# A change to a kernel

A Trainium2 kernel in raw Bass. Each change is traced through the code before it is run; then its result is given, and at the end why.

## The inputs

From the reference program:

~~~python
D_MODEL = 1024
BATCH = 1
SEQ = 1024
DEPTH = 1
ATTN_HEADS = 8
ATTN_HEAD_DIM = 64
ATTN_V_DIM = 2 * ATTN_HEAD_DIM
ATTN_WIDTH = ATTN_HEADS * 2 * ATTN_HEAD_DIM
Q_BLOCK = 128
CONV_WIDTH = 512
CONV_K = 3
POOL_WINDOWS = (2, 4, 8, 16)
POOL_GROUP = 128
POOL_WIDTH = POOL_GROUP * len(POOL_WINDOWS)
N_BRANCH = 3
D_FF = -(-8 * D_MODEL // (3 * 256)) * 256
EPS = 1e-6
OFF_Q = 0
OFF_K = OFF_Q + ATTN_WIDTH
OFF_V = OFF_K + ATTN_WIDTH
OFF_CB = OFF_V + ATTN_WIDTH
OFF_CC = OFF_CB + CONV_WIDTH
OFF_CH = OFF_CC + CONV_WIDTH
OFF_POOL = OFF_CH + CONV_WIDTH
OFF_GATE = OFF_POOL + POOL_WIDTH
IN_COLS = OFF_GATE + N_BRANCH * D_MODEL
kernel_name = "hybrid_diffattn_conv_pool_gated"
_drawn_inputs = setup_inputs
def setup_inputs(seed: int = 0) -> dict:
    key = jax.random.key(seed)
    ks = jax.random.split(key, 24)
    f32 = jnp.float32
    nrm = lambda k, shape, fan_in: jax.random.normal(k, shape, f32) * fan_in ** -0.5
    gain = lambda k, shape: 1.0 + 0.02 * jax.random.normal(k, shape, f32)
    L, D = DEPTH, D_MODEL
    return {
        "x": jax.random.normal(ks[0], (BATCH, SEQ, D), f32),
        "g_pre_mix": gain(ks[1], (L, D)),
        "w_in": nrm(ks[2], (L, D, IN_COLS), D),
        "b_gate": 0.02 * jax.random.normal(ks[3], (L, N_BRANCH * D), f32),
        "lambda_q1": 0.1 * jax.random.normal(ks[4], (L, ATTN_HEAD_DIM), f32),
        "lambda_k1": 0.1 * jax.random.normal(ks[5], (L, ATTN_HEAD_DIM), f32),
        "lambda_q2": 0.1 * jax.random.normal(ks[6], (L, ATTN_HEAD_DIM), f32),
        "lambda_k2": 0.1 * jax.random.normal(ks[7], (L, ATTN_HEAD_DIM), f32),
        "subln_g": gain(ks[8], (L, ATTN_V_DIM)),
        "w_attn_proj": nrm(ks[9], (L, ATTN_WIDTH, D), ATTN_WIDTH),
        "conv_w": nrm(ks[10], (L, CONV_K, CONV_WIDTH), CONV_K),
        "w_conv_proj": nrm(ks[11], (L, CONV_WIDTH, D), CONV_WIDTH),
        "pool_w": nrm(ks[12], (L, len(POOL_WINDOWS), POOL_GROUP, POOL_GROUP), POOL_GROUP),
        "pool_scale": 1.0 + 0.1 * jax.random.normal(ks[13], (L, POOL_WIDTH), f32),
        "w_pool_proj": nrm(ks[14], (L, POOL_WIDTH, D), POOL_WIDTH),
        "w_out": nrm(ks[15], (L, D, D), D),
        "g_post_mix": gain(ks[16], (L, D)),
        "g_pre_ffn": gain(ks[17], (L, D)),
        "w_gate_up": nrm(ks[18], (L, D, 2 * D_FF), D),
        "w_down": nrm(ks[19], (L, D_FF, D), D_FF),
        "g_post_ffn": gain(ks[20], (L, D)),
    }
def setup_inputs(seed=0):
    import zlib
    import numpy as np
    out = dict(_drawn_inputs(seed))
    spreads = {}
    factors = {'b_gate': 8.0,
     'lambda_k1': 4.161,
     'lambda_q2': 4.429,
     'subln_g': 6.254,
     'g_post_mix': 3.472,
     'g_pre_ffn': 3.462,
     'g_post_ffn': 18.538,
     'pool_scale': 2.692}
    for name, (base, spread) in spreads.items():
        noise = np.random.default_rng([zlib.crc32(name.encode()), seed]).standard_normal(out[name].shape)
        drawn = base * np.exp(spread * noise) if base else spread * noise
        out[name] = __import__('jax').numpy.asarray(drawn.astype(out[name].dtype))
    for name, factor in factors.items():
        out[name] = (out[name] * factor).astype(out[name].dtype)
    return out
~~~

## The kernel

This version passes the check below. Parts that the changes do not touch are left out, as marked.

~~~python
import math
from contextlib import ExitStack, contextmanager
import concourse.bass as bass
from concourse import mybir
F32 = mybir.dt.float32
F32R = mybir.dt.float32r
ALU = mybir.AluOpType
ACT = mybir.ActivationFunctionType
AX_X = mybir.AxisListType.X
P = 128
HALF = 512
EPS = 1e-6
MASKED = -1e30
WINDOWS = (2, 4, 8, 16)
HH, LL = 0, 1
PASSES = ((HH, HH), (HH, LL), (LL, HH))
class Count:
    def __init__(self):
        self.first, self.step, self.turn = 0, 0, 0
    def at(self, plus=0):
        v = self.first + plus
        return self.turn * self.step + v if self.step else v
    def slot(self, ring, plus=0):
        assert self.step % ring == 0
        return (self.first + plus) % ring
    def rounds(self, ring, plus=0):
        v = (self.first + plus) // ring
        return self.turn * (self.step // ring) + v if self.step else v
    def next(self, by=1):
        self.first += by
@contextmanager
def turns(eng, n, advance):
    before = {c: c.first for c in advance}
    with eng.Fori(0, n) as turn:
        for c, step in advance.items():
            c.step, c.turn = step, turn
        yield turn
        for c, step in advance.items():
            assert c.first - before[c] == step, (c.first - before[c], step)
            c.first, c.step, c.turn = before[c] + n * step, 0, 0
def wait_for(eng, sem, value):
    if not isinstance(value, int) or value > 0:
        eng.wait_ge(sem, value)
def wait_apart(eng, passed, sem, value):
    wait_for(eng, sem, value)
    if not isinstance(value, int):
        eng.sem_inc(passed, 1)
def build(nc, x, g_pre_mix, w_in, b_gate, lambda_q1, lambda_k1, lambda_q2, lambda_k2, subln_g,
          w_attn_proj, conv_w, w_conv_proj, pool_w, pool_scale, w_pool_proj, w_out, g_post_mix,
          g_pre_ffn, w_gate_up, w_down, g_post_ffn, out):
    _, S, D = x.shape
    HD = lambda_q1.shape[1]
    HV = 2 * HD
    HEADS = w_attn_proj.shape[1] // HV
    CW = conv_w.shape[2]
    CT = CW // P
    KT = D // P
    TT = S // P
# ... lines 59 to 62 left out
    assert S == D == 2 * HALF and KT == TT == HEADS == 8 and HV == P and CT == len(WINDOWS) == 4 and FC == 11
    OFF_Q, OFF_K, OFF_V = 0, D, 2 * D
    OFF_CB = 3 * D
# ... lines 66 to 74 left out
    with ctx:
        def sem(name):
            return ctx.enter_context(nc.semaphore(name))
# ... lines 78 to 81 left out
        RF = R2 + 65536
        RRAW = RF + 32768
# ... lines 84 to 88 left out
        def at(name, shape, dt, offset):
            return nc.alloc_sbuf_tensor_at(name, shape, dt, offset=offset)
# ... lines 91 to 96 left out
        w_o = at("w_o", [P, 2, KT, D], F32R, R2)
# ... lines 98 to 100 left out
        w_d = at("w_d", [P, 2, 2, 2, D], F32R, R2)
        ff_sum = at("ff_sum", [P, TT, D], F32, R2 + 32768)
        w_v = at("w_v", [P, 2, KT, D], F32R, R2)
        qt = at("qt", [P, 2, 2, S], F32R, R2)
        kt = at("kt", [P, 2, 2, S], F32R, R2 + 16384)
        vh = at("vh", [P, 2, 2, TT, HV], F32R, R2 + 32768)
        pt = at("pt", [P, 2, 2, TT, P], F32R, R2 + 49152)
        ya = at("ya", [P, 2, HEADS, S], F32R, R2)
# ... lines 109 to 120 left out
        x_pair = [at(f"x_pair{b}", [P, KT, 2 * P], F32, RF + 16384 + 8192 * b) for b in range(2)]
        x_b1 = at("x_b1", [P, HALF], F32, RF)
        x_a1 = at("x_a1", [P, HALF], F32, RF + 2048)
        x_a2 = at("x_a2", [P, HALF], F32, RF + 4096)
        conv_in = at("conv_in", [P, 2, 2 + S], F32, RF + 6144)
        stage = at("stage", [P, 2, S], F32, RM)
        x_raw = {name: at(f"x_raw_{name}", [P, 4, P], F32, RM + 8192 + 2048 * j)
                 for j, name in enumerate(("T1", "T2", "T3", "T4"))}
# ... lines 129 to 139 stand in the diff
        u_row = at("u_row", [P, 2, HV], F32, RF + 28672 + 2048)
        merged = at("merged", [P, KT, S], F32, RF)
        T_SLOTS = ("T3", "B11", "B21", "T2", "T4", "B22", "T1")
        t_op = {name: at(f"t_op_{name}", [P, 2, 4, P], F32R, RF + 4096 * j if j < 6 else RT)
                for j, name in enumerate(T_SLOTS)}
        pair = [at(f"pair{b}", [P, KT, 2 * P], F32, (RF + 24576, RRAW)[b]) for b in range(2)]
        raw_down = at("raw_down", [P, 2, 1024], F32, RF + 24576)
# ... lines 147 to 158 left out
        g_post_mix_b = at("g_post_mix_b", [P, D], F32, RM)
        g_pre_ffn_b = at("g_pre_ffn_b", [P, D], F32, RM + 4096)
        x1 = at("x1", [P, 2, D], F32, RM + 8192)
        row = at("row", [P, D], F32, RT)
        silu = at("silu", [P, S], F32, RM)
        hf_raw = at("hf_raw", [P, S], F32, RM + 4096)
        g_post_ffn_b = at("g_post_ffn_b", [P, D], F32, RM)
# ... lines 166 to 169 left out
        out_t = at("out_t", [P, TT, D], F32, RF)
# ... lines 171 to 177 left out
        g_sub = const("g_sub", [P, HV])
# ... lines 179 to 192 left out
        ps = ctx.enter_context(nc.psum_tensor("ps", [P, 8, 512], F32))
        TB = (4, 5)
# ... lines 195 to 201 stand in the diff
        conv_dram = nc.dram_tensor("conv_scratch", (CW, S), F32).ap()
        u_dram = nc.dram_tensor("u_scratch", (4 * P, S), F32).ap()
        hf_dram = nc.dram_tensor("hf_scratch", (FF, S), F32).ap()
# ... lines 205 to 208 left out
        evacuated = [sem(f"evacuated{i}") for i in range(4)]
# ... lines 210 to 218 left out
        squared, rstd_ready, rows_ready = sem("squared"), sem("rstd_ready"), sem("rows_ready")
        sp_passed, act_passed, pool_passed = sem("sp_passed"), sem("act_passed"), sem("pool_passed")
# ... lines 221 to 227 stand in the diff
        u_lo_ready, u_ready = sem("u_lo_ready"), sem("u_ready")
        pv_done, o_squared, o_scaled, y_ready = sem("pv_done"), sem("o_squared"), sem("o_scaled"), sem("y_ready")
        y_stored = [sem(f"y_stored{i}") for i in range(2)]
# ... lines 231 to 276 left out
        for j in (0, 2):
            XQ += [("U", OFF_POOL + j * P, j * P), ("G", OFF_GATE + D + j * P, D + j * P)]
        XQ += [("G", OFF_GATE + D + j * P, D + j * P) for j in (4, 6, 8, 10)]
# ... lines 280 to 288 left out
        def part_of(buf, c, half, pad=0):
# ... lines 290 to 304 left out
        def wait_evacuated(eng, g, plus=0):
            eng.wait_ge(evacuated[g.slot(4, plus)], g.rounds(4, plus + 4))
        block = ctx.enter_context(nc.Block())
        @block.sync
        def _(sp):
            n = Count()
            def load(src, cols=P):
                slot = n.slot(2)
                wait_apart(sp, sp_passed, w_lo, n.at(-1))
# ... lines 314 to 316 left out
                sp.dma_start(dst, src).then_inc(raw_landed[slot], 16)
                n.next()
            def tile_of(w, first, cols=P):
                return w[0].rearrange("(k p) c -> p k c", p=P)[:, :, bass.ds(first, cols)]
            def v_tile(m):
                k, c = v_part(m)
                return w_in[0, 0:D, OFF_V + c.start:OFF_V + c.stop].rearrange("(k p) c -> p k c", p=P)[:, k, :]
            for m in range(KT):
                sp.dma_start(first_tile(m).rearrange("p (k c) -> p k c", c=HALF), v_tile(m))\
                    .then_inc(first_landed[m], 16)
                if m == 3:
                    sp.dma_start(x_tile[:, 1, :], x[0, P:2 * P, :]).then_inc(x_first[1], 16)
# ... lines 329 to 332 left out
            with turns(sp, (HEADS - 2) // 2, {n: 4}) as it:
                for j in range(2):
                    load(tile_of(w_in, it * (2 * P) + (OFF_K + P * (2 + j))))
                    load(tile_of(w_in, it * (2 * P) + (OFF_Q + P * (2 + j))))
            for j in range(6):
# ... lines 338 to 344 stand in the diff
                    sp.wait_ge(xt_lo, 7 * (q - 1))
                sp.dma_start(x_pair[q % 2][:, :, :], tile_of(w_in, col, 2 * P)).then_inc(x_pair_landed[q % 2], 16)
            sp.wait_ge(x_products, made(NQ - 1, "P1"))
            for j in range(4, 8):
                load(tile_of(w_in, OFF_GATE + 2 * D + P * j))
            for m in range(KT):
# ... lines 351 to 353 left out
                if m == 5:
                    for b in range(4):
                        sp.wait_ge(conv_stored[b], 16 * 2)
# ... lines 357 to 368 left out
            quad = Count()
            def load_pair(b, first, col):
                if not first:
                    wait_apart(sp, sp_passed, t_lo, quad.at(-1) * 7)
                sp.dma_start(pair[b][:, :, :], tile_of(w_gate_up, col, 2 * P)).then_inc(pair_landed[b], 16)
                quad.next()
            sp.wait_ge(m_lo, TT)
# ... lines 376 to 378 left out
            sp.wait_ge(w_lo, n.at())
            load_pair(1, True, 2 * P + FF)
            with turns(sp, FC - 2, {quad: 2}) as it:
                load_pair(0, False, it * (2 * P) + 4 * P)
                load_pair(1, False, it * (2 * P) + (4 * P + FF))
            def load_down(src):
                slot = n.slot(2)
                wait_apart(sp, sp_passed, w_lo, n.at(-1))
                sp.dma_start(raw_down[:, slot, :], src).then_inc(raw_landed[slot], 16)
                n.next()
            stored = Count()
            def down_chunk(c):
                for f in range(2):
                    load_down(w_down[0, bass.ds(c * (2 * P) + P * f, P), :])
                for b in range(4):
                    wait_apart(sp, sp_passed, hf_stored[b], stored.at(1) * 16)
                stored.next()
                for f in range(2):
                    load_down(hf_dram[bass.ds(c * (2 * P) + P * f, P), :])
            sp.wait_ge(t_lo, 7 * (QUADS - 1))
            for f in range(2):
                load_down(w_down[0, P * f:P * (f + 1), :])
            sp.wait_ge(first_stored, 32)
            for f in range(2):
                load_down(hf_dram[P * f:P * (f + 1), :])
            with turns(sp, FC - 1, {n: 4, stored: 1}) as it:
                down_chunk(it + 1)
            for i in range(TT):
                sp.wait_ge(out_ready, i + 1)
                sp.dma_start(out[0, P * i:P * (i + 1), :], out_t[:, i, :]).then_inc(out_stored, 16)
            sp.wait_ge(out_stored, 16 * TT)
        @block.gpsimd
        def _(pool):
            x_h = x[0]
            step, g = Count(), Count()
            def did(ins):
                ins.then_inc(pool_step, 1)
                step.next()
                pool.wait_ge(pool_step, step.at())
            def rstd_of(b, kind):
                pool.wait_ge(half_ready, 1)
                did(pool.tensor_scalar(rstd[:, b, kind:kind + 1], ssq[:, b, kind:kind + 1], 1.0 / D, EPS,
# ... lines 421 to 428 left out
                pool.dma_start(lam_in[:, n, :], lam[0, :].partition_broadcast(P)).then_inc(lam_landed, 16)
            pool.dma_start(g_sub[:, :], subln_g[0, :].partition_broadcast(P)).then_inc(lam_landed, 16)
# ... lines 431 to 438 stand in the diff
                wait_for(pool, rows_ready, i - 1)
                rstd_of(i % 2, 0)
# ... lines 441 to 449 left out
            for c in range(2):
                did(pool.memset(mask[:, c, :], 0.0))
                pool.affine_select(out=mask[:, c, :], in_=mask[:, c, :], compare_op=ALU.is_ge, fill=MASKED,
                                   base=0, pattern=[[-1, P]], channel_multiplier=1).then_inc(mask_ready, 1)
# ... lines 454 to 466 stand in the diff
                pool.dma_start(conv_k[:, k, :], conv_w[0, k].rearrange("(c p) -> p c", p=P),
                               allow_slow_non_contiguous=True).then_inc(small_landed, 16)
            pool.dma_start(scale_p[:, :], pool_scale[0].rearrange("(c p) -> p c", p=P),
                           allow_slow_non_contiguous=True).then_inc(small_landed, 16)
            t, heads_in, heads_out = Count(), Count(), Count()
            pool.sem_inc(y_free, 2)
            def norm(i):
                b = i % 2
                pool.wait_ge(o_squared, t.at(1))
                wait_apart(pool, pool_passed, y_ready, t.at(-1))
                did(pool.tensor_scalar(o_scale[:, b:b + 1], o_ssq[:, b:b + 1], 1.0 / HV, EPS, ALU.mult, ALU.add))
# ... lines 478 to 481 left out
            def store_y(par, h):
                pool.wait_ge(tr_free[1], heads_out.at(1) * (TT + TT // 2) + TT)
                pool.dma_start(y_dram[bass.ds(h, 1)].rearrange("a p c -> (a p) c"),
# ... lines 485 to 497 stand in the diff
                        pool.wait_ge(y_stored[1 - par], heads_out.rounds(2, 1) * 16)
                        pool.sem_inc(y_free, 1)
            head(0, 0, first=True)
            with turns(pool, (HEADS - 2) // 2, {t: 16, step: 32, heads_in: 2, heads_out: 2}) as it:
                head(1, it * 2 + 1)
                head(0, it * 2 + 2)
            head(1, HEADS - 1, last=True)
            norm(6)
            norm(7)
            store_y(1, HEADS - 1)
            def xn_whole(dst, kh, half):
                s = slice(HALF * half, HALF * (half + 1))
                pool.tensor_tensor(dst, xn[:, HH, 4 * kh:4 * kh + 4, s].bitcast(F32),
                                   xn[:, LL, 4 * kh:4 * kh + 4, s].bitcast(F32), ALU.add).then_inc(xs_added, 1)
            pool.wait_ge(gates_first, 2)
            pool.wait_ge(pv_done, HEADS * TT)
# ... lines 514 to 518 left out
            for m in (2, 3):
                for half in range(2):
                    gi = 2 * TT + 2 * (m - 2) + half
                    pool.wait_ge(evacuated[gi % 4], gi // 4 + 1)
# ... lines 523 to 525 left out
            pool.tensor_tensor(s_raw[4][:, LL], s_raw[4][:, HH], s_raw[2][:, LL], ALU.subtract).then_inc(xs_added, 1)
            for m in (4, 5):
                for half in range(2):
                    gi = 2 * TT + 2 * (m - 2) + half
                    pool.wait_ge(evacuated[gi % 4], gi // 4 + 1)
# ... lines 531 to 557 left out
            def gate_used(n):
                gi = G_ATTN + 2 * n + 1 + 2 * min(max(n - 2, 0), 4) if n < KT else G_CONV + 2 * (n - KT) + 1
                pool.wait_ge(evacuated[gi % 4], gi // 4 + 1)
            pool.wait_ge(x_products, 7 * NQ)
            for h in range(HEADS):
# ... lines 563 to 566 left out
            for j in range(4):
                for half in range(2):
                    gi = G_TAIL + 2 * j + half
                    pool.wait_ge(evacuated[gi % 4], gi // 4 + 1)
                pool.dma_start(gate_dram[2 * D + P * (4 + j):2 * D + P * (5 + j), :], stage[:, j % 2, :])\
# ... lines 572 to 598 left out
            tile = Count()
            def residual(b, i, last=False):
                wait_apart(pool, pool_passed, squared, tile.at(TT + 1))
                rstd_of(b, 1)
                pool.wait_ge(x1_ready, tile.at(1))
                pool.dma_start(x1_dram[bass.ds(i * P, P), :], x1[:, b, :]).then_inc(x1_stored[b], 16)
                wait_apart(pool, pool_passed, x1_squared, tile.at(1))
                rstd_of(b, 2)
                if not last:
                    pool.wait_ge(x1_stored[b], tile.rounds(2, 2) * 16)
                    pool.wait_ge(hn_rows, tile.at(1))
                    pool.dma_start(x1[:, b, :], x_h[bass.ds((i + 2) * P, P), :]).then_inc(x_landed[b], 16)
                tile.next()
            with turns(pool, (TT - 2) // 2, {tile: 2, step: 4}) as it:
# ... lines 613 to 617 left out
            pool.wait_ge(tr_free[0], TT + HEADS * TT + 4)
            pool.wait_ge(tr_free[1], TT + HEADS * (TT + TT // 2) + 4)
            def whole(dst, kh, half):
                s = slice(HALF * half, HALF * (half + 1))
                pool.tensor_tensor(dst, hn[:, HH, 4 * kh:4 * kh + 4, s].bitcast(F32),
                                   hn[:, LL, 4 * kh:4 * kh + 4, s].bitcast(F32), ALU.add).then_inc(s_added, 1)
            whole(s_raw[2][:, HH], 0, 0)
            whole(s_raw[4][:, HH], 1, 0)
            pool.wait_ge(tr_free[1], TT + HEADS * (TT + TT // 2) + TT)
# ... lines 627 to 629 left out
            pool.tensor_tensor(s_raw[4][:, LL], s_raw[4][:, HH], s_raw[2][:, LL], ALU.subtract).then_inc(s_added, 1)
# ... lines 631 to 635 left out
            hidden = Count()
            with turns(pool, FC - 1, {hidden: 4}) as it:
                for c, half in ((0, 0), (0, 1), (1, 1), (1, 0)):
                    wait_apart(pool, pool_passed, hidden_ready, hidden.at(1))
                    pool.dma_start(hf_dram[bass.ds(it * (2 * P) + (2 * P + P * c), P), HALF * half:HALF * (half + 1)],
# ... lines 641 to 652 left out
        def _(act):
            n, r, g, p = Count(), Count(), Count(), Count()
            tr = [Count(), Count()]
            junk = ps[:, 6:8, :].rearrange("p a b -> p (a b)")
            def copy(dst, src, **kw):
                return act.activation(dst, src, ACT.Copy, **kw)
            def split(dst, elems=1024, cols=0, free=None):
                slot = n.slot(2)
                act.wait_ge(raw_landed[slot], n.rounds(2, 2 - KT) * 16)
# ... lines 662 to 664 left out
                copy(dst, src.rearrange("p (k c) -> p k c", c=cols) if cols else src).then_inc(w_hi, 1)
# ... lines 666 to 671 left out
            def transposed_hi(b, dst, blocks=4):
                wait_apart(act, act_passed, tr_done[b], tr[b].at(1))
                copy(dst, ps[:, TB[b], 0:P * blocks].rearrange("p (k t) -> p k t", t=P)).then_inc(tr_hi, 1)
                tr[b].next()
# ... lines 676 to 690 left out
            for m in range(KT):
                k, c = v_part(m)
                act.wait_ge(first_landed[m], 16)
                copy(w_v[:, HH, k, c], first_tile(m).rearrange("p (k c) -> p k c", c=HALF)).then_inc(w_hi, 1)
# ... lines 695 to 699 left out
            for i in range(TT):
# ... lines 701 to 706 left out
                if i == 3:
                    act.wait_ge(lam_dots, 2)
# ... lines 709 to 718 stand in the diff
                     scale=(1.0, HD ** -0.5)[which]).then_inc(proj_hi, 1)
                p.next()
            def raw_gates(which, half):
                act.wait_ge(proj_done, p.at(1))
                copy(gates_raw[:, which, HALF * half:HALF * (half + 1)], ps[:, PROJ_BANK, :]).then_inc(proj_lo, 1)
                p.next()
            def first_gates():
                act.wait_ge(diff_ready, HEADS * TT)
# ... lines 727 to 731 left out
            def sigmoid_half(dst, bias_col):
                wait_apart(act, act_passed, groups_done, g.at(1))
                act.activation(dst, ps[:, g.slot(4), :], ACT.Sigmoid, bias=bias_col)\
                    .then_inc(evacuated[g.slot(4)], 1)
# ... lines 736 to 739 left out
            def tokens(buf, m):
                return lambda half: buf[:, bass.ds(m, 1), HALF * half:HALF * (half + 1)]\
# ... lines 742 to 750 left out
            def take_u_lo(i):
                act.wait_ge(pv_done, t.at(-1))
                wait_for(act, u_ready, t.at(-2))
                copy(u_lo[:, :], ps[:, U_BANK, HV:2 * HV]).then_inc(u_lo_ready, 1)
# ... lines 755 to 761 left out
            def y_hi(par, i):
                if i == 0:
# ... lines 764 to 774 stand in the diff
                    before = (i - 1) % TT
                    for b in range(before // 4 + 1):
# ... lines 777 to 782 left out
                    split_ring((proj_done, p.at()))
                    first_gates()
# ... lines 785 to 792 stand in the diff
                        else:
                            proj_hi_of(1 - par, i // 4, i // 2 % 2)
# ... lines 795 to 798 left out
                if lag < 3 and not (first and i < 2):
                    square_o((i - 2) % TT)
# ... lines 801 to 813 stand in the diff
            for i in range(TT):
                step_of(1, i, last=True)
# ... lines 816 to 826 left out
            pr, sums_n = Count(), Count()
            def x_hi_of(name, q, summed=False):
# ... lines 829 to 834 left out
                copy(x_op[name][:, HH], src).then_inc(xt_hi, 1)
            def x_s_hi(kept):
                copy(s_op[kept][:, HH], s_raw[kept][:, LL]).then_inc(xs_hi, 1)
            def x_copy(dst, bank):
                copy(dst[:, :], ps[:, bank, :]).then_inc(x_copied, 1)
# ... lines 840 to 843 left out
            def direct_part(q):
# ... lines 845 to 856 left out
                else:
                    done = copy(part, src)
# ... lines 859 to 899 left out
            act.wait_ge(y_stored[0], 16 * HEADS // 2)
# ... lines 901 to 939 left out
            for m in range(KT):
# ... lines 941 to 943 left out
                if m < 4:
                    act.wait_ge(d_ready, 2 * m + 2)
                    copy(yp[:, HH, m, :], d_raw[:, :]).then_inc(d_hi, 1)
# ... lines 947 to 957 left out
            def merged_hi(i, newer=0):
                wait_apart(act, act_passed, groups_done, g.at(-newer))
                copy(ring[:, r.slot(2), HH, :].rearrange("p (k t) -> p k t", t=P),
                     merged[:, :, bass.ds(i * P, P)]).then_inc(m_hi, 1)
# ... lines 962 to 992 left out
            def silu_half(half):
                act.wait_ge(groups_done, g.at(1))
                act.activation(silu[:, HALF * half:HALF * (half + 1)], ps[:, g.slot(4), :], ACT.Silu)\
                    .then_inc(evacuated[g.slot(4)], 1)
# ... lines 997 to 999 left out
            def t_hi_of(name, b, summed=False):
# ... lines 1001 to 1006 left out
                copy(t_op[name][:, HH], src).then_inc(t_hi, 1)
            def bank_copy(dst, bank):
                copy(dst[:, :], ps[:, bank, :]).then_inc(copied, 1)
# ... lines 1010 to 1012 left out
            def ff_quad(kind, first=False, last=False):
# ... lines 1014 to 1028 left out
                if not last:
                    t_hi_of("T3", 1 - kind, True)
                    act.wait_ge(pair_landed[1 - kind], quad.rounds(2, 3) * 16)
# ... lines 1032 to 1057 left out
            def split_down(dst, free=None):
                slot = n.slot(2)
                act.wait_ge(raw_landed[slot], n.rounds(2, 2 - KT) * 16)
# ... lines 1061 to 1063 left out
                copy(dst, src if len(dst.shape) == 2 else src.rearrange("p (a c) -> p a c", a=2)).then_inc(w_hi, 1)
                n.next()
            def s_hi_of(kept):
                copy(s_op[kept][:, HH], s_raw[kept][:, LL]).then_inc(s_hi, 1)
# ... lines 1068 to 1096 left out
            with turns(act, FC - 3, {pr: 14, quad: 2, chunk: 1, sums_n: 8}):
# ... lines 1098 to 1108 left out
            with turns(act, (FC - 3) // 2, {n: 8, g: 4 * TT}):
# ... lines 1110 to 1122 left out
        def _(dve):
            n, r, g, p = Count(), Count(), Count(), Count()
            tr = [Count(), Count()]
            trs, step = Count(), Count()
            def did(ins):
                ins.then_inc(dve_step, 1)
                step.next()
                dve.wait_ge(dve_step, step.at())
            def lo(dst, src, hi):
                return dve.tensor_tensor(dst, src, hi.bitcast(F32), ALU.subtract)
            def split(buf, elems=1024, cols=0):
# ... lines 1134 to 1136 left out
                lo(buf(LL), src.rearrange("p (k c) -> p k c", c=cols) if cols else src, buf(HH)).then_inc(w_lo, 1)
# ... lines 1138 to 1142 left out
            def transposed_lo(b, buf, blocks=4):
                dve.wait_ge(tr_hi, trs.at(1))
                lo(buf(LL), ps[:, TB[b], 0:P * blocks].rearrange("p (k t) -> p k t", t=P), buf(HH))\
                    .then_inc(tr_free[b], 1)
                trs.next()
# ... lines 1148 to 1155 left out
            for m in range(KT):
                k, c = v_part(m)
                dve.wait_ge(w_hi, n.at(1))
                lo(w_v[:, LL, k, c], first_tile(m).rearrange("p (k c) -> p k c", c=HALF), w_v[:, HH, k, c])\
# ... lines 1160 to 1168 left out
            for i in range(TT):
# ... lines 1170 to 1182 left out
                if i == 4:
                    dve.wait_ge(lam_exps, 1)
# ... lines 1185 to 1191 stand in the diff
                buf, s = (kt, qt)[which], slice(HALF * half, HALF * (half + 1))
                dve.scalar_tensor_tensor(buf[:, par, LL, s], ps[:, proj_bank(first, half), :], (1.0, HD ** -0.5)[which],
# ... lines 1194 to 1204 stand in the diff
                did(dve.reciprocal(rsums[:, s, :], sums[:, s, :]))
                did(dve.tensor_scalar(d_scale[:, b:b + 1], sums[:, s, 0:1], rsums[:, s, 1:2], neg_lam[:, :],
# ... lines 1207 to 1222 left out
            def sum_u(i):
                dve.wait_ge(u_lo_ready, t.at(-1))
                dve.tensor_tensor(u_row[:, i % 2, :], ps[:, U_BANK, 0:HV], u_lo[:, :], ALU.add).then_inc(u_ready, 1)
            def y_lo(par, i):
                transposed_lo(1, lambda s: y_out[:, par, s, P * i:P * (i + 1)].rearrange("p (k t) -> p k t", t=P), 1)
            def step_of(par, i, lag=0, first=False, last=False):
# ... lines 1229 to 1241 left out
                if lag == 1:
                    split_next()
# ... lines 1244 to 1251 stand in the diff
                    sum_u((i - 2) % TT)
                if not (first and i < 4):
                    y_lo(par if i >= 4 else 1 - par, (i - 4) % TT)
# ... lines 1255 to 1268 stand in the diff
            for i in range(TT):
                step_of(1, i, last=True)
# ... lines 1271 to 1276 left out
            sums_n, t_n = Count(), Count()
# ... lines 1278 to 1287 left out
            def x_lo_of(name, q):
                dve.wait_ge(xt_hi, t_n.at(1))
                src = x_raw[name][:, :, :] if name in x_raw else corner(x_pair[q % 2], name)
                lo(x_op[name][:, LL], src, x_op[name][:, HH]).then_inc(xt_lo, 1)
                t_n.next()
            def x_s_lo(kept, n_hi):
                dve.wait_ge(xs_hi, n_hi)
                lo(s_op[kept][:, LL], s_raw[kept][:, LL], s_op[kept][:, HH]).then_inc(xs_lo, 1)
# ... lines 1296 to 1364 left out
            dve.wait_ge(pv_done, HEADS * TT)
            did(dve.tensor_tensor(s_raw[1][:, LL], xn[:, HH, 0:4, HALF:S].bitcast(F32),
                                  xn[:, LL, 0:4, HALF:S].bitcast(F32), ALU.add))
            split_next()
            dve.wait_ge(xs_added, 1)
            dve.tensor_tensor(s_raw[3][:, LL], s_raw[2][:, HH], s_raw[1][:, LL], ALU.subtract).then_inc(xs_summed, 1)
            dve.wait_ge(xs_summed, 1)
            dve.wait_ge(xs_added, 2)
            dve.tensor_tensor(s_raw[1][:, LL], s_raw[1][:, LL], s_raw[1][:, HH], ALU.add).then_inc(xs_summed, 1)
            x_s_lo(3, 1)
            dve.wait_ge(xs_summed, 2)
            dve.tensor_tensor(s_raw[2][:, LL], s_raw[1][:, LL], s_raw[2][:, HH], ALU.subtract).then_inc(xs_summed, 1)
            dve.wait_ge(x_pair_landed[0], 16)
            dve.wait_ge(y_stored[1], 16 * HEADS // 2)
# ... lines 1379 to 1420 left out
            def pool_out(c):
                for half in range(2):
                    dve.wait_ge(yp_hi, 2 * c + half + 1)
                    s = slice(HALF * half, HALF * (half + 1))
                    dve.scalar_tensor_tensor(yp[:, LL, c, s], ps[:, g.slot(4), :], scale_p[:, c:c + 1],
                                             yp[:, HH, c, s].bitcast(F32), ALU.mult, ALU.subtract)\
                        .then_inc(evacuated[g.slot(4)], 1)
# ... lines 1428 to 1431 left out
            for m in range(KT):
# ... lines 1433 to 1440 left out
                for half in range(2):
                    dve.wait_ge(groups_done, g.at(1))
                    s = slice(HALF * half, HALF * (half + 1))
                    dve.tensor_tensor(merged[:, m, s], gate[:, s], ps[:, g.slot(4), :], ALU.mult)\
                        .then_inc(evacuated[g.slot(4)], 1)
                    g.next()
                if m < 4:
                    dve.wait_ge(d_hi, m + 1)
                    lo(yp[:, LL, m, :], d_raw[:, :], yp[:, HH, m, :]).then_inc(d_lo, 1)
# ... lines 1450 to 1457 left out
            for j in range(KT):
# ... lines 1459 to 1461 left out
                for turn, (m1, half) in enumerate(order):
# ... lines 1463 to 1470 left out
                    dve.tensor_tensor(gated[:, turn % 2, :], gate[:, s], ps[:, g.slot(4), :], ALU.mult)\
                        .then_inc(evacuated[g.slot(4)], 1)
# ... lines 1473 to 1481 left out
            def residual(b, i, first=False, last=False):
# ... lines 1483 to 1487 left out
                for half in range(2):
                    s = slice(HALF * half, HALF * (half + 1))
                    dve.scalar_tensor_tensor(row[:, s], ps[:, g.slot(4), :], rstd[:, b, 1:2], g_post_mix_b[:, s],
                                             ALU.mult, ALU.mult).then_inc(evacuated[g.slot(4)], 1)
# ... lines 1492 to 1494 left out
                dve.wait_ge(x_landed[b], tile.rounds(2, TT) * 16)
# ... lines 1496 to 1514 left out
            def hidden(half, newer):
# ... lines 1516 to 1518 left out
                dve.tensor_tensor(hf_raw[:, s], silu[:, s], ps[:, g.slot(4), :], ALU.mult)\
                    .then_inc(evacuated[g.slot(4)], 1)
# ... lines 1521 to 1532 left out
            def t_lo_of(name, b):
                dve.wait_ge(t_hi, t_n.at(1))
                src = t_raw[name][:, :, :] if name in t_raw else corner(pair[b], name)
                lo(t_op[name][:, LL], src, t_op[name][:, HH]).then_inc(t_lo, 1)
# ... lines 1537 to 1555 left out
            def ff_quad(kind, first=False, last=False):
                alpha, beta, gamma = BANKS[kind]
                t_lo_of("T1", kind)
                if not last:
                    dve.wait_ge(pair_landed[1 - kind], quad.rounds(2, 3) * 16)
# ... lines 1561 to 1601 left out
            def s_lo_of(kept, n_hi):
                dve.wait_ge(s_hi, n_hi)
                lo(s_op[kept][:, LL], s_raw[kept][:, LL], s_op[kept][:, HH]).then_inc(s_lo, 1)
            g.next()
            dve.wait_ge(groups_done, G_FFN)
            dve.wait_ge(tr_free[0], TT + HEADS * TT + TT)
# ... lines 1608 to 1610 left out
            dve.tensor_tensor(s_raw[3][:, LL], s_raw[2][:, HH], s_raw[1][:, LL], ALU.subtract).then_inc(s_summed, 1)
            dve.wait_ge(s_summed, 1)
            dve.wait_ge(s_added, 3)
            dve.tensor_tensor(s_raw[1][:, LL], s_raw[1][:, LL], s_raw[1][:, HH], ALU.add).then_inc(s_summed, 1)
# ... lines 1615 to 1617 left out
            dve.tensor_tensor(s_raw[2][:, LL], s_raw[1][:, LL], s_raw[2][:, HH], ALU.subtract).then_inc(s_summed, 1)
# ... lines 1619 to 1657 left out
            def add_down(par, first=False):
                for i in range(TT):
                    for half in range(2):
# ... lines 1661 to 1666 left out
                        done.then_inc(evacuated[g.slot(4)], 1)
# ... lines 1668 to 1684 left out
            for i in range(TT):
                for half in range(2):
                    dve.wait_ge(groups_done, g.at(1))
                    f = ff_sum[:, i, HALF * half:HALF * (half + 1)]
                    dve.tensor_tensor(f, f, ps[:, g.slot(4), :], ALU.add).then_inc(evacuated[g.slot(4)], 1)
# ... lines 1690 to 1697 left out
        def _(pe):
            n, r, g, p = Count(), Count(), Count(), Count()
            tr = [Count(), Count()]
# ... lines 1701 to 1716 left out
            def transpose_rows(b, src, blocks=4):
                wait_for(pe, tr_free[b], tr[b].at())
# ... lines 1719 to 1721 left out
                tr[b].next()
# ... lines 1723 to 1755 left out
            t = Count()
            heads_v = Count()
# ... lines 1758 to 1783 left out
            def diff_transposed(i):
                pe.wait_ge(diff_ready, t.at())
                for b in range(i // 4 + 1):
                    blocks = min(4, i + 1 - 4 * b)
# ... lines 1788 to 1794 stand in the diff
                wait_for(pe, u_ready, t.at(-2))
                for k in range(i + 1):
                    pe.matmul(ps[:, U_BANK, 0:2 * HV], pt[:, i % 2, HH, k, :], vh[:, par, :, k, :],
                              start=k == 0, stop=k == i, skip_group_check=True)
                    last = pe.matmul(ps[:, U_BANK, 0:HV], pt[:, i % 2, LL, k, :], vh[:, par, HH, k, :],
                                     start=False, stop=k == i, skip_group_check=True)
                last.then_inc(pv_done, 1)
# ... lines 1802 to 1804 left out
            def step_of(par, i, lag=0, first=False, last=False):
# ... lines 1806 to 1816 left out
                if lag == 1:
                    pe.wait_ge(exp_done, 2 * HEADS * TT)
# ... lines 1819 to 1833 left out
            with turns(pe, (HEADS - 2) // 2, {n: 4, p: 8, t: 16, tr[0]: 16, tr[1]: 24, heads_v: 2}):
# ... lines 1835 to 1839 left out
            r.next(2 * HEADS + 2)
# ... lines 1841 to 1851 left out
            def x_product(bank, name, block, opens=False):
                for k in range(4):
                    for a, b in PASSES:
                        last = pe.matmul(ps[:, bank, :], x_op[name][:, a, k, :], block(b, k),
                                         start=opens and (k, a, b) == (0, HH, HH),
                                         stop=(k, a, b) == (3, LL, HH), skip_group_check=True)
# ... lines 1858 to 1889 left out
            for b in range(2):
                pe.wait_ge(tr_free[b], tr[b].at())
# ... lines 1892 to 1907 left out
            pe.wait_ge(y_landed, 16 * HEADS)
# ... lines 1909 to 1949 left out
            for b in range(2):
                pe.wait_ge(tr_free[b], tr[b].at())
# ... lines 1952 to 2060 left out
~~~

## The check

Each version is built for the chip and then run in the instruction-level simulator with its race detector on. The run must end, and the outputs must be finite and agree with the reference within bounds. A version can fail by a data race, a semaphore race, a deadlock, NaN or inf, wrong values, a read of memory that it has not written, or a refusal by the build. The simulator fills memory that was never written with NaN and refuses most reads of bytes that still belong to an earlier tile.

## Change 1, to the kernel above

~~~diff
--- before.py
+++ after.py
@@ -129,11 +129,10 @@
         x_tile = at("x_tile", [P, 2, D], F32, RF)
         xs_tile = at("xs_tile", [P, 2, D], F32, RF + 8192)
         g_pre_mix_b = at("g_pre_mix_b", [P, D], F32, RF + 16384)
-        v_out = at("v_out", [P, 2, 2, HALF], F32, RF + 20480)
+        v_out = at("v_out", [P, 2, 2, HALF], F32R, RF + 20480)
         e_t = at("e_t", [P, 2, 2, S], F32, RF)
         diff = at("diff", [P, 2, S], F32, RF + 16384)
         gates_raw = at("gates_raw", [P, 2, S], F32, R2 + 16384)
-        v_raw = at("v_raw", [P, TT, HV], F32, RF + 24576)
         y_row = at("y_row", [P, 2, HV], F32, RF + 28672)
         junk_o = at("junk_o", [P, HV], F32, RF + 28672 + 1024)
         u_lo = at("u_lo", [P, HV], F32, RF + 28672 + 1536)
@@ -195,7 +194,7 @@
         U_BANK, PROJ_BANK = 6, 7
         def proj_bank(first, part):
             return (U_BANK, PROJ_BANK)[part % 2] if first else PROJ_BANK
-        v_dram = nc.dram_tensor("v_scratch", (S, D), F32).ap()
+        v_dram = nc.dram_tensor("v_scratch", (2, S, D), F32).ap()
         y_dram = nc.dram_tensor("y_scratch", (HEADS, P, 2 * S), F32).ap()
         x1_dram = nc.dram_tensor("x1_scratch", (S, D), F32).ap()
         gate_dram = nc.dram_tensor("gate_scratch", (3 * D, S), F32).ap()
@@ -221,7 +220,8 @@
         pool_step, dve_step = sem("pool_step"), sem("dve_step")
         v_stored = [sem(f"v_stored{i}") for i in range(4)]
         lam_dots, lam_exps = sem("lam_dots"), sem("lam_exps")
-        v_landed, v_hi, v_lo = sem("v_landed"), sem("v_hi"), sem("v_lo")
+        v_landed = [sem(f"v_landed{i}") for i in range(2)]
+        v_high = sem("v_high")
         proj_done, proj_hi, proj_lo = sem("proj_done"), sem("proj_hi"), sem("proj_lo")
         scores_done, max_ready, exp_done = sem("scores_done"), sem("max_ready"), sem("exp_done")
         diff_ready = sem("diff_ready")
@@ -338,7 +338,8 @@
                 load(tile_of(w_in, OFF_GATE + P * j))
             for q, (kind, col, _) in enumerate(XQ):
                 if q < 2:
-                    sp.wait_ge(v_lo, HEADS)
+                    for b in range(2):
+                        sp.wait_ge(v_landed[b], 32 * HEADS // 2)
                     sp.wait_ge(tr_free[0], TT + HEADS * TT)
                     sp.wait_ge(tr_free[1], TT + HEADS * (TT + TT // 2))
                 else:
@@ -431,8 +432,9 @@
             def store_v(i):
                 for half in range(2):
                     wait_evacuated(pool, g)
-                    pool.dma_start(v_dram[P * i:P * (i + 1), HALF * half:HALF * (half + 1)], v_out[:, i % 2, half, :])\
-                        .then_inc(v_stored[2 * (i % 2) + half], 16)
+                    for a in range(2):
+                        pool.dma_start(v_dram[a, P * i:P * (i + 1), HALF * half:HALF * (half + 1)],
+                                       v_out[:, a, half, :].bitcast(F32)).then_inc(v_stored[2 * a + half], 16)
                     g.next()
             for i in range(TT):
                 pool.wait_ge(squared, i + 1)
@@ -454,13 +456,14 @@
                 pool.wait_ge(mask_ready, c + 1)
             store_v(TT - 2)
             store_v(TT - 1)
-            def load_v(h):
-                pool.dma_start(v_raw[:, :, :],
-                               v_dram.rearrange("(t p) c -> p t c", p=P)[:, :, bass.ds(h * HV, HV)])\
-                    .then_inc(v_landed, 16)
+            def load_v(par, h):
+                for a in range(2):
+                    pool.dma_start(vh[:, par, a].bitcast(F32),
+                                   v_dram[a].rearrange("(t p) c -> p t c", p=P)[:, :, bass.ds(h * HV, HV)])\
+                        .then_inc(v_landed[par], 16)
             for b in range(4):
-                pool.wait_ge(v_stored[b], 16 * TT // 2)
-            load_v(0)
+                pool.wait_ge(v_stored[b], 16 * TT)
+            load_v(0, 0)
             pool.dma_start(bias_g[:, :], b_gate[0].rearrange("(m p) -> p m", p=P),
                            allow_slow_non_contiguous=True).then_inc(small_landed, 16)
             for k in range(3):
@@ -485,13 +488,13 @@
                                y_out[:, par].rearrange("p s t -> p (s t)").bitcast(F32)).then_inc(y_stored[par], 16)
                 heads_out.next()
             def head(par, h, first=False, last=False):
-                if not last:
-                    pool.wait_ge(v_lo, heads_in.at(1))
-                    load_v(h + 1)
-                    heads_in.next()
                 for i in range(TT):
                     if not (first and i < 2):
                         norm((i - 2) % TT)
+                    if i == 2 and not last:
+                        wait_apart(pool, pool_passed, pv_done, heads_in.at() * TT)
+                        load_v(1 - par, h + 1)
+                        heads_in.next()
                     if i == 5 and not first:
                         store_y(1 - par, h - 1)
                     if i == 7 and not first:
@@ -709,10 +712,11 @@
                     act.activation(lam_exp[:, :], lam_dot[:, :], ACT.Exp).then_inc(lam_exps, 1)
                 for half in range(2):
                     act.wait_ge(groups_done, g.at(1))
-                    wait_for(act, v_stored[2 * (i % 2) + half], 16 * (i // 2))
-                    copy(v_out[:, i % 2, half, :], ps[:, g.slot(4), :]).then_inc(evacuated[g.slot(4)], 1)
+                    for a in range(2):
+                        wait_for(act, v_stored[2 * a + half], 16 * i)
+                    copy(v_out[:, HH, half, :], ps[:, g.slot(4), :]).then_inc(v_high, 1)
                     g.next()
-            t, heads_in, heads_out = Count(), Count(), Count()
+            t, heads_out = Count(), Count()
             def proj_hi_of(par, which, half, first=False):
                 act.wait_ge(proj_done, p.at(1))
                 copy((kt, qt)[which][:, par, HH, HALF * half:HALF * (half + 1)], ps[:, proj_bank(first, half), :],
@@ -764,11 +768,6 @@
                     heads_out.next()
                     act.wait_ge(y_free, heads_out.at())
                 transposed_hi(1, y_out[:, par, HH, P * i:P * (i + 1)].rearrange("p (k t) -> p k t", t=P), 1)
-            def split_v(par):
-                act.wait_ge(v_landed, heads_in.at(1) * 16)
-                wait_for(act, pv_done, heads_in.at(-1) * TT)
-                copy(vh[:, par, HH], v_raw[:, :, :]).then_inc(v_hi, 1)
-                heads_in.next()
             def step_of(par, i, lag=0, first=False, last=False):
                 if lag < 2 and not (first and i < 1):
                     wait_for(act, pv_done, t.at(-2))
@@ -785,8 +784,6 @@
                 if not lag:
                     if i in (2, 6):
                         split_ring((proj_done, p.at()))
-                    if i == 4 and not last:
-                        split_v(1 - par)
                     if i % 2 == 1:
                         if last:
                             raw_gates(i // 4, i // 2 % 2)
@@ -801,13 +798,12 @@
                 t.next()
             for half in range(2):
                 proj_hi_of(0, 0, half, first=True)
-            split_v(0)
             split_ring((proj_done, p.at()))
             for half in range(2):
                 proj_hi_of(0, 1, half, first=True)
             for i in range(TT):
                 step_of(0, i, first=True)
-            with turns(act, (HEADS - 2) // 2, {n: 4, r: 4, p: 8, t: 16, tr[0]: 16, tr[1]: 24, heads_in: 2, heads_out: 2}):
+            with turns(act, (HEADS - 2) // 2, {n: 4, r: 4, p: 8, t: 16, tr[0]: 16, tr[1]: 24, heads_out: 2}):
                 for par in (1, 0):
                     for i in range(TT):
                         step_of(par, i)
@@ -1185,7 +1181,13 @@
                     did(dve.tensor_tensor(neg_lam[:, :], lam_exp[:, 1:2], lam_exp[:, 0:1], ALU.subtract))
                     did(dve.tensor_scalar(neg_lam[:, :], neg_lam[:, :], -LAMBDA_INIT, None, ALU.add))
                     did(dve.tensor_scalar(g_sub[:, :], g_sub[:, :], 1.0 - LAMBDA_INIT, None, ALU.mult))
-                g.next(2)
+                for half in range(2):
+                    dve.wait_ge(v_high, 2 * i + half + 1)
+                    for b in range(2):
+                        wait_for(dve, v_stored[2 * b + half], 16 * i)
+                    lo(v_out[:, LL, half, :], ps[:, g.slot(4), :], v_out[:, HH, half, :])\
+                        .then_inc(evacuated[g.slot(4)], 1)
+                    g.next()
             t = Count()
             def proj_lo_of(par, which, half, first=False):
                 dve.wait_ge(proj_hi, p.at(1))
@@ -1194,11 +1196,6 @@
                                          buf[:, par, HH, s].bitcast(F32), ALU.mult, ALU.subtract)\
                     .then_inc(proj_lo, 1)
                 p.next()
-            heads_in = Count()
-            def split_v(par):
-                dve.wait_ge(v_hi, heads_in.at(1))
-                lo(vh[:, par, LL], v_raw[:, :, :], vh[:, par, HH]).then_inc(v_lo, 1)
-                heads_in.next()
             def difference(i):
                 w, s, b = P * (i + 1), i % 4, i % 2
                 dve.wait_ge(exp_done, t.at(1) * 2)
@@ -1244,8 +1241,6 @@
                 if not lag:
                     if i in (2, 6):
                         split_next()
-                    if i == 4 and not last:
-                        split_v(1 - par)
                     if i % 2 == 1 and not last:
                         proj_lo_of(1 - par, i // 4, i // 2 % 2)
                 if lag < 3 and not (first and i < 2):
@@ -1255,14 +1250,15 @@
                 t.next()
             for half in range(2):
                 proj_lo_of(0, 0, half, first=True)
-            split_v(0)
             split_next()
             for half in range(2):
                 proj_lo_of(0, 1, half, first=True)
             dve.wait_ge(mask_ready, 2)
+            for b in range(4):
+                dve.wait_ge(v_stored[b], 16 * TT)
             for i in range(TT):
                 step_of(0, i, first=True)
-            with turns(dve, (HEADS - 2) // 2, {n: 4, r: 4, p: 8, t: 16, trs: 40, step: 48, heads_in: 2}):
+            with turns(dve, (HEADS - 2) // 2, {n: 4, r: 4, p: 8, t: 16, trs: 40, step: 48}):
                 for par in (1, 0):
                     for i in range(TT):
                         step_of(par, i)
@@ -1788,7 +1784,7 @@
                     transpose_rows(b, diff[:, i % 2, HALF * b:HALF * b + P * blocks], blocks)
             def weighted_values(par, i, newer):
                 if i == 0:
-                    pe.wait_ge(v_lo, heads_v.at(1))
+                    pe.wait_ge(v_landed[par], heads_v.rounds(2, 2) * 32)
                     heads_v.next()
                 for b in range(i // 4 + 1):
                     pe.wait_ge(tr_free[b], tr[b].at(-newer[b]))
~~~

### Trace

1. Inventory of the diff.
- `v_out` becomes F32R, indexed [part, half]; `v_raw` goes.
- `v_dram` gains a leading dimension of 2.
- `v_landed` becomes two semaphores; `v_high` is new; `v_hi` and `v_lo` go.
- SP: the q < 2 gate now waits on `v_landed[b]`.
- Pool: `store_v` issues two DMAs per half. `load_v` writes `vh` directly; inside the heads it is issued at i == 2, except in the last head, after a `pv_done` wait (none in head 0).
- ACT: the V copy writes only the HH part and increments `v_high`; `split_v` goes.
- DVE: it computes the LL part and increments `evacuated`, and waits on `v_stored` before the heads; `split_v` goes.
- PE: `weighted_values` waits on `v_landed[par]`.

2. Byte ranges. `v_out` is 2·2·512·4 = 8192 bytes, RF+20480 to RF+28672, with HH in the first 4096 and LL in the second. `x_tile` and `xs_tile` end at RF+16384, and `g_pre_mix_b` ends at RF+20480. `y_row` starts at RF+28672. The buffer keeps its size and meets no neighbour of its own phase.

3. Can HH of row i be overwritten too early? ACT waits `wait_for(act, v_stored[2 * a + half], 16 * i)` for both a. Each `v_stored[2a+half]` gets 16 per row, so row 0 waits for nothing, row 3 waits for 48 and row 7 for 112. Row i-1's DMAs have then all landed. DVE's read of HH for row i-1 came before `evacuated`, hence before those DMAs. Closed by that wait.

4. Is LL safe? DVE waits `v_high` at 2i+half+1: 1 and 2 for row 0, 15 and 16 for row 7. It then waits the same `v_stored` counts and writes `v_out[:, LL, half]`. The increment of `v_high` is on the ACT copy itself, so the HH read is ordered. Both engines read the bank one after the other, and PE may reuse it only after `evacuated`, now on the later reader. One inc per group remains, and DVE's `g` still advances by 2 per row.

5. Could a `v_stored` wait be met by a later DMA's increments? Row i's DMA follows `wait_evacuated`, which needs DVE's inc, which follows both engines' waits at 16·i. No increment beyond the awaited count is in flight. Totals are 16·8 = 128, and both `pool.wait_ge(v_stored[b], 16 * TT)` and DVE's new wait ask for 128.

6. The tighter store chain is a deadlock question. Formerly row i needed rows up to i-2 stored; now it needs row i-1. The closing calls `store_v(TT - 2)` and `store_v(TT - 1)` suggest that the Pool loop stores row i-2 in its trip i, so row i-1 is stored in trip i+1. That trip first waits `squared` ≥ i+2 and `rows_ready` ≥ i. The second is row i-1 scaled, already done. The first needs ACT to square row i+1 before its V copy of row i. Lines 441 to 449 (Pool) and 701 to 706 (ACT) are left out, so whether ACT squares ahead is not visible. DVE's new `v_high` wait likewise blocks it until PE has made V of row i. DVE's scaling order in lines 1160 to 1182 and PE's order in lines 1723 to 1755 are left out as well. This stays an open risk; no printed line makes the cycle.

7. The lambda chain. ACT at i == 3 waits `lam_dots` 2 before its V copy. DVE at i == 4 waits `lam_exps` 1, which ACT issues in trip 3. DVE enters trip 4 after V row 3, which ACT also does in trip 3 after the exp. The producer of the dots is not shown. If it is DVE in any trip up to 3, ahead of that trip's V code, nothing loops.

8. Does `load_v(0, 0)` hit live `w_v`? `w_v` is 65536 bytes from R2, and `vh` is 16384 bytes from R2+32768, so they overlap. The load waits for all stores; each store followed `evacuated`, then `v_high`, then `groups_done` for all sixteen groups. PE's last read of `w_v` is therefore behind it. `load_v(1, 1)` is later on the same queue. Neighbours `kt` (to R2+32768) and `pt` (from R2+49152) are disjoint from `vh`.

9. `vh` reuse per head. Head 0, i = 2: `heads_in.at()` is 0, no wait, load into par 1, a first use. In the loop at turn 0, head(1, 1) waits `pv_done` ≥ 8 and then loads head 2 into par 0, whose reader head 0 ended at 8. head(0, 2) waits 16 and loads head 3 into par 1. At turn 2, head(0, 6) waits 48 and loads head 7 into par 1, last read by head 5, which ended at 48. The Count advances 2 per turn, as declared, and `last` skips the load. The old waits of `split_v` on `pv_done` are replaced exactly.

10. Can Pool's placement starve PE? Head 1's first PV needs `v_landed[1]` ≥ 32. Its load follows norm(0) of head 0, which needs only head 0's row 0. Pool's later waits at i = 5 and 7 come after the load. In head h, norm(0) needs head h's values, loaded one head earlier. No cycle.

11. PE counts. `heads_v.rounds(2, 2) * 32` gives 32 for heads 0 and 1. In the loop with first = 1 it is (1 + turn)·32 for the odd head and (2 + turn)·32 for the even one, so head 2 waits 64, head 3 waits 64 and head 6 waits 128. Each load is two DMAs of 16 on one semaphore. The Trainium skill's DMA page warns that a shared semaphore is trustworthy only at its full count. Here the next load on that parity is held until `pv_done` passes the head, so only the full 32 can satisfy the wait. The SP wait 32·8//2 = 128 equals four loads per parity.

12. Waits lost with the removed splits. `diff` slot 1 is RF+20480 to RF+24576, exactly `v_out` HH, which DMAs read. DVE previously learned of the stores through `v_landed` and `v_hi`; the new `dve.wait_ge(v_stored[b], 16 * TT)` stands before `step_of(0, i)`. ACT writes `e_t` only over RF to RF+16384; scores come from PE after its transposes, which cover `x_tile` through the scaled rows. `x_pair1` overlies `v_out` LL, and the `v_landed` gate implies those stores landed. The two `tr_free` gates still guard `diff` and the y rows.

13. Operands. `vh[:, par, a].bitcast(F32)` is [P, 8, 128], matching `v_dram[a]` rearranged as p, t, c. Both sides are float32 under the casts, so the DMA does not cast. ACT and DVE write F32R outputs, so both parts are rounded before storage, as the split did after loading. The elements reaching `vh` are therefore the same two parts. DVE has one PSUM input and one SBUF input in `lo`. Every element of both DRAM planes is written by eight rows times two halves before the first load.

14. Weighing. The byte, count and ordering checks close. The riskiest new access is the direct DMA into `vh`, closed by the `v_stored` wait at first and then by `wait_apart(pool, pool_passed, pv_done, heads_in.at() * TT)`. What remains is step 6: the single-buffered store chain and DVE's new wait could form a deadlock if squaring, row scaling or PE's transposes run in an unfavourable order in the omitted lines. The forecast is a pass, with deadlock as the main alternative.

Verdict before the run: it passes the check (chance of passing: 69 in 100).

### Result

The version passed the check. It also gave the right result on a Trainium2 chip.

## Why change 1 passed

A near version failed with a data race:

~~~text
RaceCondition: Single-core race (core 0)
WRITE(diff_99) without proper synchronization with prior op READ(v_out_97) that updates v_stored0 to 128, but this WRITE only waited on v_stored0 >= 112. The prior op is SDMA packets on SWDGE queue 0 (qPoolDynamic) engines 0,1,2,3,4,5,6,7,8,9,10,11,12,13,14,15 (#39 on engine 0).
Prior Instruction I-617 :  PL DMACopy wait:S[evacuated2]>=4 out=[dt.float32@v_scratch_set+917504:[[1024, 128], [1, 512]]] in=[dt.float32@v_out_97_set:[[2048, 128], [1, 512]]] queue=qPoolDynamic mode=Copy oob_is_err=True cce_op=AluOpType.bypass single_packet=False ant_dge_precooked=False  update:S[v_stored0]+=16
[cut]
~~~

From that version to this one:

~~~diff
--- before.py
+++ after.py
@@ -1255,4 +1255,6 @@
                 proj_lo_of(0, 1, half, first=True)
             dve.wait_ge(mask_ready, 2)
+            for b in range(4):
+                dve.wait_ge(v_stored[b], 16 * TT)
             for i in range(TT):
                 step_of(0, i, first=True)
~~~

The weakest place is the first write of `diff` slot 1 after the V stores. `diff` slot 1 and the HH part of `v_out` both occupy RF+20480 to RF+24576. In the earlier kernel, DVE passed `dve.wait_ge(v_hi, ...)` in `split_v(0)`. That stood behind `v_landed`, and so behind Pool's waits on all four `v_stored`. The change removes that chain. DVE's last V trip waits only 16·7 = 112, which covers rows 0 to 6. The added `dve.wait_ge(v_stored[b], 16 * TT)` asks for 128 before `step_of(0, i)`.

The near version lacks only that loop. Its message shows a `diff_99` write that waited for `v_stored0` >= 112, against the DMA read of `v_out_97` that raises it to 128. The DRAM offset 917504 is 7·128·1024, so I-617 stores row 7, half 0, plane 0. `evacuated2` >= 4 fits group 14. The write's own instruction is not printed; likely it is DVE's in `difference`, at i = 1.

The code gives the overlap and the message gives the missing order. The DMA page gives the rule: data has moved only at the full completion count, and `evacuated` precedes the store, so it cannot show that the store has finished reading.

The trace in hindsight. The deciding step was 12. It found the exact overlap of `diff` slot 1 with `v_out` HH, named the lost route through `v_landed` and `v_hi`, and named the new wait that replaces it. Steps 5, 9 and 11 recount correctly: totals of 128, `pv_done` waits of 8, 16 and 48, and landing waits of 32, 64 and 128. Step 14 ranks the `vh` load as riskiest, while the near run broke at `diff`. Steps 6 and 7 rested on left-out lines, as they said; the pass settles both deadlock doubts. Steps 4 and 12 also leaned on PE's unprinted waits, and step 8 on its unprinted increment of `groups_done`.

To carry over. When a change removes a staging step between a DMA store and the reuse of its source bytes, list every later buffer over those bytes. Check that each writer is still ordered after the last store, here by a wait for its full count, itself or through a chain of waits behind it, not the count of the row before it.
